# A change to a kernel

A Trainium2 kernel in raw Bass. Each change is traced through the code before it is run; then its result is given, and at the end why.

## The inputs

From the reference program:

~~~python
D_MODEL = 1024
BATCH = 1
SEQ = 512
DEPTH = 2
N_MIXERS = 2
N_A_LAYERS = (DEPTH + 1) // 2
N_B_LAYERS = DEPTH // 2
HEAD_DIM = 64
ATTN_SCALE = HEAD_DIM ** -0.5
A_DILATED = ((128, 1), (512, 4), (2048, 16))
A_N_GROUPS = 3
A_HEADS_PER_GROUP = D_MODEL // HEAD_DIM
A_HEADS = A_N_GROUPS * A_HEADS_PER_GROUP
A_GROUP_WIDTH = A_HEADS_PER_GROUP * HEAD_DIM
A_IN_COLS = A_N_GROUPS * 3 * A_GROUP_WIDTH
B_HEADS = D_MODEL // HEAD_DIM
B_WIDTH = B_HEADS * HEAD_DIM
B_IN_COLS = 3 * B_WIDTH + B_HEADS
Q_BLOCK = 128
REL_BUCKETS = 32
REL_MAX_DIST = 2048
N_GROUPS = 4
EXPERTS_PER_GROUP = 4
N_EXPERTS = N_GROUPS * EXPERTS_PER_GROUP
EXPERT_FF = D_MODEL // 4
TOP_K_IN_GROUP = 2
EPS = 1e-6
NEG_INF = -1e30
DEPTH_2 = 1
SSM_WIDTH = D_MODEL // 2
SSM_GROUP_SIZE = 16
SSM_GROUPS = SSM_WIDTH // SSM_GROUP_SIZE
SSM_STATE = 64
DT_MIN = 1e-3
DT_MAX = 1e-1
POOL_WIDTH = D_MODEL // 2
POOL_WINDOWS = (2, 4, 8, 16)
POOL_GROUPS = len(POOL_WINDOWS)
_drawn_inputs = setup_inputs
def setup_inputs(seed=0):
    out = dict(first_inputs(seed))
    for name, value in second_inputs(seed + 1).items():
        if name != "x":
            out[name + "_2"] = value
    return out
def setup_inputs(seed=0):
    import zlib
    import numpy as np
    out = dict(_drawn_inputs(seed))
    spreads = {}
    factors = {'norm_mix': 8.0,
     'norm_ffn': 4.099,
     'rel_bias': 4.679,
     'a_q_norm': 8.0,
     'a_k_norm': 8.0,
     'b_f_bias': 8.0,
     'b_q_norm': 8.0,
     'b_k_norm': 8.0,
     'router_group_b': 8.0,
     'router_expert_b': 8.0,
     'b_in_2': 40.01,
     'ssm_log_dt_2': 46.904,
     'ssm_lam_re_2': 64.0,
     'ssm_lam_im_2': 44.152,
     'ssm_b_re_2': 62.744,
     'ssm_b_im_2': 64.0,
     'ssm_c_re_2': 62.552,
     'ssm_c_im_2': 63.672,
     'ssm_b_glu_2': 64.0,
     'norm_g_2': 8.0,
     'ssm_d_2': 2.771,
     'ssm_w_glu_2': 7.877,
     'pool_scale_2': 8.0}
    for name, (base, spread) in spreads.items():
        noise = np.random.default_rng([zlib.crc32(name.encode()), seed]).standard_normal(out[name].shape)
        drawn = base * np.exp(spread * noise) if base else spread * noise
        out[name] = __import__('jax').numpy.asarray(drawn.astype(out[name].dtype))
    for name, factor in factors.items():
        out[name] = (out[name] * factor).astype(out[name].dtype)
    return out
~~~

## The kernel

This version passes the check below. Parts that the changes do not touch are left out, as marked.

~~~python
from contextlib import ExitStack
import numpy as np
import concourse.bass as bass
from concourse import mybir
F32 = mybir.dt.float32
F32R = mybir.dt.float32r
ALU = mybir.AluOpType
ACT = mybir.ActivationFunctionType
AX = mybir.AxisListType.X
P = 128
SEQ = 512
D = 1024
KT = D // P
# ... lines 14 to 16 left out
PAIRS = HEADS // 2
GROUPS = 3
DILATION = (1, 4, 16)
N_EXP = 16
EPG = 4
FF = D // 4
EPS = 1e-6
# ... lines 24 to 27 left out
ARENA = 23616
# ... lines 29 to 31 left out
SG = 32
SC = 16
SP_ = 64
ST = SG * SP_ // P
CH = 8
NCH = SEQ // CH
ADA_AFTER = ((1, 1, 0), (2, 1, 1), (2, 1, 1))
POOL_WINDOWS = (2, 4, 8, 16)
COLS = {}
def _columns():
    at = 0
# ... lines 43 to 50 left out
def weight_order():
    order = [("w_ada0", n) for n in range(16)]
# ... lines 53 to 60 left out
    def moe(layer):
        def expert(e):
            return [(f"w_{x}{layer}", 2 * e + n) for n in range(2) for x in ("gate", "up")]
        found = []
        for e in range(N_EXP):
            found += expert(e)
            if e % EPG == 0 and e:
                found += [(f"w_down{layer}", KT * (e // EPG - 1) + n) for n in range(KT)]
        return found + [(f"w_down{layer}", KT * 3 + n) for n in range(KT)]
    order += moe(0)
# ... lines 71 to 78 stand in the diff
    def __init__(self, sem):
        self.sem, self.count, self.steps, self.reached = sem, 0, [], {}
    def wait(self, marks):
        for mark in marks:
            if mark is None:
                continue
            sem, value = mark
            if self.reached.get(sem.name, 0) < value:
                self.reached[sem.name] = value
                self.steps.append((None, (sem, value), {}, None))
    def do(self, instruction, *args, after=(), signal=True, **kw):
        self.wait(after)
        if not signal:
            self.steps.append((instruction, args, kw, None))
            return None
        self.count += 1
        self.steps.append((instruction, args, kw, (self.sem, 1)))
        return (self.sem, self.count)
    def last(self):
        return (self.sem, self.count) if self.count else None
    def play(self, engine):
        for instruction, args, kw, inc in self.steps:
# ... lines 101 to 104 left out
            else:
                instruction(*args, **kw).then_inc(*inc)
class Rotation:
    def __init__(self, tiles):
        self.tiles, self.users, self.n = tiles, [[] for _ in tiles], -1
    def take(self):
        self.n += 1
        i = self.n % len(self.tiles)
        users, self.users[i] = self.users[i], []
        return i, self.tiles[i], users
    def used(self, i, *marks):
        self.users[i] += marks
def build(nc, a, out):
    ctx = ExitStack()
    with ctx:
        def sb(name, shape, dt=F32):
            return ctx.enter_context(nc.sbuf_tensor(name, shape, dt))
        def sem(name):
            return ctx.enter_context(nc.semaphore(name))
        bank = [ctx.enter_context(nc.psum_tensor(f"bank{i}", [P, 512], F32)) for i in range(8)]
        pe, act, dve, pool = (Lane(sem(f"{n}_done")) for n in ("pe", "act", "dve", "pool"))
        sp = Lane(sem("sp_unused"))
        V, S, T, G = nc.vector, nc.scalar, nc.tensor, nc.gpsimd
        dma_count = {}
        def dma(lane, engine, dst, src, s, after=()):
            lane.wait(after)
            dma_count[s.name] = dma_count.get(s.name, 0) + 16
            lane.steps.append((engine.dma_start, (dst, src), {}, (s, 16)))
            return (s, dma_count[s.name])
        def everything():
            return [lane.last() for lane in (pe, act, dve, pool)]
        def phase():
            marks = everything()
            for lane in (pe, act, dve, pool):
                lane.wait(marks)
        mul, add, sub = ALU.mult, ALU.add, ALU.subtract
        x = sb("x", [P, KT, SEQ])
        h_high = sb("h_high", [P, KT, SEQ], F32R)
        h_low = sb("h_low", [P, KT, SEQ], F32R)
# ... lines 144 to 146 left out
        slot_sem = [sem(f"slot{i}_loaded") for i in range(SLOTS)]
# ... lines 148 to 154 left out
        eps = sb("eps", [P, 1])
        gain = sb("gain", [P, 4])
        rs = sb("rs", [P, SEQ])
# ... lines 158 to 161 left out
        edge = sb("edge", [P, 4, 16])
        sq = Rotation([sb(f"sq{i}", [P, SEQ]) for i in range(2)])
        vals = Rotation([sb(f"val{i}", [P, SEQ]) for i in range(2)])
        arena = sb("arena", [P, ARENA])
        arena_at = nc.sbuf_base - 4 * ARENA
# ... lines 167 to 173 left out
        def cut(at, shape):
            n = int(np.prod(shape))
            assert at + n <= ARENA, (at, n)
            names = "abcd"[:len(shape)]
            v = arena[:, at:at + n]
            if len(shape) > 1:
                v = v.rearrange(f"p ({' '.join(names)}) -> p {' '.join(names)}",
                                **{k: s for k, s in zip(names, shape)})
            return v
        def col(name, i=0, n=1):
            return cols[:, COLS[name][0] + i:COLS[name][0] + i + n]
        s_cols, s_const, s_x, s_bias, s_scratch, s_out = (sem(n) for n in (
            "columns_loaded", "constants_loaded", "x_loaded", "bias_rows", "scratch_moved", "out_stored"))
        cols_in = dma(sp, nc.sync, cols[:, :], a["cols"], s_cols)
        for dst, src in ((ident, "ident"), (halves, "halves"), (ones, "ones")):
# ... lines 189 to 191 left out
        order = weight_order()
# ... lines 193 to 229 left out
        def matmuls(steps, after):
            pe.wait(after)
            for n, (o, w, m, start, stop) in enumerate(steps):
                mark = pe.do(T.matmul, o, w, m, start=start, stop=stop, signal=n == len(steps) - 1)
            return mark
        def transposes(steps, after):
            pe.wait(after)
            for n, (o, i) in enumerate(steps):
                mark = pe.do(T.transpose, o, i, ident[:i.shape[0], :i.shape[0]], signal=n == len(steps) - 1)
            return mark
        class Unit:
# ... lines 241 to 249 left out
            def times(self, o, moving, after=(), cols=range(KT), first=True, last=True, final=True):
                pe.wait([self.ready, *after])
                steps = []
                for n, k in enumerate(cols):
                    high, low, mark = moving(n)
                    pe.wait([mark])
# ... lines 256 to 265 left out
        def halve(value, high, low, after, dst_free=(), engine=None):
            m = act.do(S.activation, high, value, ACT.Copy, after=[*after, *dst_free])
            lane, e = engine or (dve, V)
            return lane.do(e.tensor_tensor, low, value, high.bitcast(F32), sub, after=[m, *dst_free])
        eps_set = dve.do(V.memset, eps[:, :], EPS)
# ... lines 271 to 280 left out
        def ada_unit(layer, unit, banks, products=ada_prod, multiplier=(pool, G)):
# ... lines 282 to 315 left out
        def inverse_root(width, summed):
            logged = act.do(S.activation, rs[:, :], bank[2][:, :], ACT.Ln, bias=eps[:, :],
                            scale=1.0 / width, after=[summed, eps_set, *rs_free])
            norm_free[:] = [logged]
            return act.do(S.activation, rs[:, :], rs[:, :], ACT.Exp, scale=-0.5, after=[logged])
        def ln_and_exp():
            act.do(S.preload_act_table_set, "natural_log_exp_and_others", signal=False)
        class Norm:
            def __init__(self):
                self.waiting, self.n = None, 0
            def feed(self, k, mark):
                i, tile, users = sq.take()
                squared = act.do(S.activation, tile[:, :], x[:, k, :], ACT.Square, after=[mark, *users])
                self.sum_up()
                self.waiting = (i, tile, squared)
            def sum_up(self):
                if self.waiting:
                    i, tile, squared = self.waiting
                    self.summed = matmuls([(bank[2][:, :], ones[:, :], tile[:, :], self.n == 0,
                                            self.n == KT - 1)], [squared, const_in, *norm_free])
                    sq.used(i, self.summed)
                    self.n += 1
# ... lines 338 to 346 stand in the diff
                    split_next()
                found = []
# ... lines 349 to 363 left out
        norm_free, rs_free = [], []
# ... lines 365 to 581 left out
                def step(*args, after=()):
                    return dve.do(V.tensor_tensor, *args, after=[dve.last(), *after])
# ... lines 584 to 680 left out
        def project_out(name, x_gate, src, banks, started=()):
# ... lines 682 to 698 left out
        but2 = [bank[i] for i in (0, 1, 3, 4, 5, 6, 7)]
# ... lines 700 to 704 left out
        for dst, src in ((onehot, "onehot"), (masked, "masked"), (rel, "rel_bias")):
# ... lines 706 to 720 left out
        s_table = sem("bias_tile_loaded")
        sums = Norm()
# ... lines 723 to 733 left out
        stored = dma(pool, G, diag_dram, diag, s_bias, [diag_done])
# ... lines 735 to 741 left out
        src, started = attend(0, [(g, f) for f in range(PAIRS) for g in range(GROUPS)], h_in, more_ada)
        attended = everything()
        sums = project_out("w_out0", lambda n: mod[:, 0, 16 + n:17 + n], src, Rotation(but01), started)
# ... lines 745 to 751 stand in the diff
            first = cut(at + 180, [4])
            lg = cut(at + 192, [TB, 20])
            small = {n: cut(at + 272 + 16 * i, [TB, 4]) for i, n in enumerate(
                ("ge", "oh", "es", "oh1", "oh2", "tmp"))}
            one = {n: cut(at + 400 + 4 * i, [TB]) for i, n in enumerate(
                ("gmax", "gsum", "gw", "best", "m1", "m2", "w1", "w2"))}
            quad = cut(at + 448, [TB, 4, 4])
# ... lines 759 to 765 stand in the diff
                router_in = dma(pool, G, dst, src, s_router, attended)
            h_in = modulated(layer, 1, "norm_ffn", sums, [router_in])
# ... lines 768 to 770 left out
            def router_logits():
                pe.wait([rl])
                for k in range(KT):
                    high, low, mark = h_in[k]
                    pe.wait([mark])
# ... lines 776 to 842 left out
            def gated(e, parts):
# ... lines 844 to 849 left out
                for n, (si, st, m) in enumerate(parts):
                    m = dve.do(V.tensor_tensor, st, st, rb[:, :], mul, after=[spread_, m])
                    banks.used(ri, m)
                    high, low = (t[side][:, at + n, :] for t in (hid_high, hid_low))
# ... lines 854 to 856 left out
            def down(q):
                for n in range(KT):
# ... lines 859 to 861 left out
                    m = dve.do(V.scalar_tensor_tensor, x[:, n, :], b[:, :], mod[:, layer, 40 + n:41 + n],
                               x[:, n, :], mul, add, after=[done])
# ... lines 864 to 869 stand in the diff
                first_ = products(e, 0)
                if e == 0:
# ... lines 872 to 877 stand in the diff
                if e == 1:
# ... lines 879 to 886 stand in the diff
            return sums
        sums = moe(0, sums)
        s_f = sem("forget_loaded")
# ... lines 890 to 894 left out
        def forget():
            i, b, users = tr_banks.take()
            pe.wait([f_in, *users])
            for k in range(KT):
                high, low, mark = h_in[k]
                pe.wait([mark])
# ... lines 901 to 940 left out
                    decay_rows(4 + 4 * (c == 0) * (n == 1) + 8 * (c == 1) * (n == 1) + e)
# ... lines 942 to 981 stand in the diff
            c(V.scalar_tensor_tensor, par["r"], par["k"], -c1, par["ang"], mul, add)
# ... lines 983 to 1025 stand in the diff
            c(V.tensor_tensor, ca_re[:, :, n, :], t16a, t16b, sub)
# ... lines 1027 to 1050 stand in the diff
                    s_, rows = g // 2, slice(SP_ * (g % 2), SP_ * (g % 2) + SP_)
                    o = b[0:SC, P * j:P * j + P]
# ... lines 1053 to 1076 stand in the diff
            src = b[:, :]
            if permuted:
                src = src.rearrange("p (c i) -> p i c", i=CH)
                dst = dst.rearrange("p (i c) -> p i c", i=CH)
# ... lines 1081 to 1158 stand in the diff
                    g = 2 * sx + e
                    rows = slice(SP_ * e, SP_ * e + SP_)
                    o = b[:, NCH * s_:NCH * s_ + NCH]
                    steps.append((o, toep[:, g, :], u_chunks[:, g, :], True, False))
                    steps.append((o, ca_re[rows, sx, 1:, :].rearrange("p n c -> p (n c)"),
# ... lines 1164 to 1231 stand in the diff
            for j in range(2):
                i, b, users = banks2.take()
                done = unit.times(b[:, :], lambda k: ya_in[k], users, range(4 * j, 4 * j + 4),
                                  final=j == 1)
                m = act.do(S.activation, ta[:, 2 * u + j, :], b[:, :], ACT.Sigmoid,
# ... lines 1237 to 1254 stand in the diff
            for name, src, gate in (("w_branch_a", ya_in, ga), ("w_branch_b", yb_in, gb)):
                unit = Unit(name, u)
                for j in range(2):
                    n = 2 * u + j
# ... lines 1259 to 1265 stand in the diff
                n = 2 * u + j
                m = pool.do(G.tensor_tensor, ga[:, n, :], ga[:, n, :], gb[:, n, :], add,
# ... lines 1268 to 1274 stand in the diff
                       mul, mul, after=[inverse])
            stored = dma(act, S, out[:, k, :], x[:, k, :], s_out, [m])
        act.wait([stored, x_in])
        block = ctx.enter_context(nc.Block())
        @block.sync
        def _(engine):
            sp.play(engine)
        @block.tensor
        def _(engine):
            pe.play(engine)
        @block.scalar
        def _(engine):
# ... lines 1287 to 1346 left out
    edge = np.ones((P, 4, 16), np.float32)
    for n, win in enumerate(POOL_WINDOWS):
# ... lines 1349 to 1351 left out
    for layer in range(2):
# ... lines 1353 to 1384 left out
    for name, shape in (("diag_scratch", [16, 704]), ("tap_scratch", [SC, SG, P]),
                        ("u_scratch", [P, 4, CH, NCH]), ("y_scratch", [P, SG, NCH])):
# ... lines 1387 to 1392 left out
~~~

## The check

Each version is built for the chip and then run in the instruction-level simulator with its race detector on. The run must end, and the outputs must be finite and agree with the reference within bounds. A version can fail by a data race, a semaphore race, a deadlock, NaN or inf, wrong values, a read of memory that it has not written, or a refusal by the build. The simulator fills memory that was never written with NaN and refuses most reads of bytes that still belong to an earlier tile.

## Change 1, to the kernel above

~~~diff
--- before.py
+++ after.py
@@ -71,8 +71,9 @@
     order += [("w_in1", c * PAIRS + f) for f in range(PAIRS) for c in range(3)]
     order += [("w_out1", n) for n in range(KT)]
     order += moe(1)
-    order += [("w_in2", n) for n in range(32)]
+    order += [("w_in2", n) for n in (*range(8), *range(12, 16), *range(8, 12), *range(16, 26))]
     order += [("w_glu", n) for n in range(2)]
+    order += [("w_in2", n) for n in range(26, 32)]
     order += [(name, n) for n in range(4) for name in ("w_branch_a", "w_branch_b")]
     return order + [("w_out2", n) for n in range(KT)]
 class Lane:
@@ -338,9 +339,11 @@
                     self.waiting = None
             def scale(self):
                 self.sum_up()
-                ln_and_exp()
                 assert self.n == KT
-                return inverse_root(D, self.summed)
+                rooted = act.do(S.activation, rs[:, :], bank[2][:, :], ACT.Sqrt, bias=eps[:, :],
+                                scale=1.0 / D, after=[self.summed, eps_set, *rs_free])
+                norm_free[:] = [rooted]
+                return dve.do(V.reciprocal, rs[:, :], rs[:, :], after=[rooted])
             def apply(self, weight, shift, after, h_free=()):
                 inverse = self.scale()
                 while split_n[1] - sum(x is not None for x in splits[:used_n[0]]) < 2:
@@ -745,7 +748,7 @@
         w_router_high = sb("w_router_high", [P, KT, 20], F32R)
         w_router_low = sb("w_router_low", [P, KT, 20], F32R)
         moe_done = []
-        def moe(layer, sums, beside=()):
+        def moe(layer, sums, beside=lambda turn_, banks: None):
             at = 0
             router_w = cut(at, [KT, 20])
             router_b = cut(at + 160, [20])
@@ -759,7 +762,7 @@
             gates = cut(at + 512, [TB, N_EXP])
             gate_t = cut(at + 576, [SEQ])[0:16, :]
             router_rows = cut(at + 1088, [SEQ])[0:20, :]
-            silu = Rotation([cut(at + 1600 + 512 * i, [SEQ]) for i in range(6)])
+            silu = Rotation([cut(at + 1600 + 512 * i, [SEQ]) for i in range(5)])
             s_router = sem(f"router{layer}_loaded")
             for dst, src in ((router_w, a[f"w_router{layer}"]), (router_b, a[f"b_router{layer}"]),
                              (first, a["first"])):
@@ -864,6 +867,7 @@
                     banks.used(i, m)
                     if q == 3:
                         sums.feed(n, m)
+                        beside(2 * N_EXP + n, banks)
                 hid_free[q % 2] = [done]
             parts = {}
             for e in range(N_EXP):
@@ -872,6 +876,7 @@
                     logits_in = router_logits()
                 if e > 1:
                     gated(e - 1, parts.pop(e - 1))
+                beside(2 * e, banks)
                 parts[e] = [first_, products(e, 1)]
                 if e == 0:
                     gates_ready[0] = route(logits_in)
@@ -879,8 +884,7 @@
                     gated(0, parts.pop(0))
                 if e % EPG == 0 and e:
                     down(e // EPG - 1)
-                for work in beside:
-                    work(e)
+                beside(2 * e + 1, banks)
             gated(N_EXP - 1, parts.pop(N_EXP - 1))
             down(3)
             moe_done[:] = everything()
@@ -942,40 +946,50 @@
         src, started = attend(1, [(0, f) for f in range(PAIRS)], h_in, more_decay)
         attended = everything()
         sums = project_out("w_out1", lambda n: mod[:, 1, 16 + n:17 + n], src, Rotation(but01), started)
-        sums = moe(1, sums)
-        phase()
-        at = [0]
-        def take(*shape):
-            v = cut(at[0], list(shape))
-            at[0] += int(np.prod(shape))
-            return v
-        ua, za, ub, zb = (take(4, SEQ) for _ in range(4))
-        ga, gb = cut(8192, [8, SEQ]), cut(12288, [8, SEQ])
-        ca_re, ca_im = take(ST, 9, SC), take(ST, 9, SC)
-        toep = take(SG, P)
-        bt = toep.rearrange("p (r s) n -> p r s n", r=2)
-        bt_re, bt_im = bt[:, 0], bt[:, 1]
-        par = {n: take(ST) for n in ("dt", "mag", "ang", "k", "r", "cos", "sin", "are", "aim", "den",
-                                     "nre", "t1", "t2", "cre", "cim", "half_pi", "mag8")}
-        pw_re, pw_im = take(9, ST), take(9, ST)
-        work = at[0]
-        s_ssm = sem("ssm_loaded")
-        bre_t, bim_t, cre_t, cim_t = (take(ST, SC) for _ in range(4))
-        for dst, src in ((bre_t, "b_re"), (bim_t, "b_im"), (cre_t, "c_re"), (cim_t, "c_im")):
-            ssm_in = dma(pool, G, dst, a[src], s_ssm)
+        def placed(at, *shapes):
+            found = []
+            for shape in shapes:
+                found.append(cut(at, list(shape)))
+                at += int(np.prod(shape))
+            return found
+        names = ("dt", "mag", "ang", "k", "r", "cos", "sin", "are", "aim", "den", "nre", "t1", "t2", "cre",
+                 "cim", "mag8")
+        par = dict(zip(names, placed(4160, *[(ST,)] * len(names))))
+        pw_re, pw_im = placed(4432, (9, ST), (9, ST))
+        bb_re, bb_im, cre_t, cim_t, bre_t, bim_t = placed(4720, *[(ST, SC)] * 6)
+        ba_re, ba_im = placed(6720, *[(ST, CH, SC)] * 2)
+        ca_re, ca_im = placed(10816, *[(ST, 9, SC)] * 2)
+        t16a, t16b = placed(1088, *[(ST, SC)] * 2)
+        taps = cut(0, [SG, P])[0:16, :]
+        s_ssm, s_taps = sem("ssm_loaded"), sem("taps_moved")
+        tap_dram = a["tap_scratch"]
+        lre, lim = col("lam_re", 0, ST), col("lam_im", 0, ST)
         def c(fn, *args, after=(), **kw):
             return dve.do(fn, *args, after=[dve.last(), *after], **kw)
-        m = act.do(S.activation, par["dt"], col("log_dt", 0, ST), ACT.Exp)
-        c(V.tensor_tensor, par["mag"], par["dt"], col("lam_re", 0, ST), mul, after=[m])
-        m = c(V.tensor_tensor, par["ang"], par["dt"], col("lam_im", 0, ST), mul)
-        mag_done = act.do(S.activation, par["mag"], par["mag"], ACT.Exp, after=[m])
+        def cmul(out_re, out_im, xre, xim, yre, yim, t1, t2):
+            c(V.tensor_tensor, t1, xre, yre, mul)
+            c(V.tensor_tensor, t2, xim, yim, mul)
+            c(V.tensor_tensor, out_re, t1, t2, sub)
+            c(V.tensor_tensor, t1, xre, yim, mul)
+            c(V.tensor_tensor, t2, xim, yre, mul)
+            return c(V.tensor_tensor, out_im, t1, t2, add)
+        def over_c(v):
+            return v.unsqueeze(2).broadcast_to([P, ST, SC])
+        ssm = {}
+        def load_parameters():
+            for dst, src in ((bre_t, "b_re"), (bim_t, "b_im"), (cre_t, "c_re"), (cim_t, "c_im")):
+                ssm["in"] = dma(pool, G, dst, a[src], s_ssm, attended)
+            m = act.do(S.activation, par["dt"], col("log_dt", 0, ST), ACT.Exp, after=attended)
+            c(V.tensor_tensor, par["mag"], par["dt"], col("lam_re", 0, ST), mul, after=[m])
+            m = c(V.tensor_tensor, par["ang"], par["dt"], col("lam_im", 0, ST), mul)
+            ssm["mag"] = act.do(S.activation, par["mag"], par["mag"], ACT.Exp, after=[m])
         MAGIC = 1.5 * 2.0 ** 23
         two_pi = 2 * np.pi
         c1 = float(np.float32(6.28125))
         c2 = float(np.float32(np.floor((two_pi - c1) * 2 ** 22) / 2 ** 22))
         c3 = float(two_pi - c1 - c2)
         PI = float(np.nextafter(np.float32(np.pi), np.float32(0)))
-        for name, turn_, shift in (("sin", 0.0, 0.0), ("cos", 0.25, np.pi / 2)):
+        def reduced_angle(turn_, shift):
             c(V.tensor_scalar, par["k"], par["ang"], float(1 / two_pi), turn_, mul, add)
             c(V.tensor_scalar, par["k"], par["k"], MAGIC, None, add)
             c(V.tensor_scalar, par["k"], par["k"], -MAGIC, None, add)
@@ -983,43 +997,44 @@
             c(V.scalar_tensor_tensor, par["r"], par["k"], -c2, par["r"], mul, add)
             c(V.scalar_tensor_tensor, par["r"], par["k"], -c3, par["r"], mul, add)
             c(V.tensor_scalar, par["r"], par["r"], float(shift), PI, add, ALU.min)
-            m = c(V.tensor_scalar, par["r"], par["r"], -PI, None, ALU.max)
-            m = act.do(S.activation, par[name], par["r"], ACT.Sin, after=[m])
-            dve.wait([m])
-        c(V.tensor_tensor, par["are"], par["mag"], par["cos"], mul, after=[mag_done])
-        c(V.tensor_tensor, par["aim"], par["mag"], par["sin"], mul)
-        lre, lim = col("lam_re", 0, ST), col("lam_im", 0, ST)
-        c(V.tensor_tensor, par["t1"], lre, lre, mul)
-        c(V.tensor_tensor, par["t2"], lim, lim, mul)
-        c(V.tensor_tensor, par["den"], par["t1"], par["t2"], add)
-        c(V.reciprocal, par["den"], par["den"])
-        c(V.tensor_scalar, par["nre"], par["are"], -1.0, None, add)
-        for name, x1, y1, x2, y2, op in (("cre", "nre", lre, "aim", lim, add),
-                                         ("cim", "aim", lre, "nre", lim, sub)):
-            c(V.tensor_tensor, par["t1"], par[x1], y1, mul)
-            c(V.tensor_tensor, par["t2"], par[x2], y2, mul)
-            c(V.tensor_tensor, par["t1"], par["t1"], par["t2"], op)
-            c(V.tensor_tensor, par[name], par["t1"], par["den"], mul)
-        def cmul(out_re, out_im, xre, xim, yre, yim, t1, t2, lane=c, after=()):
-            lane(V.tensor_tensor, t1, xre, yre, mul, after=after)
-            lane(V.tensor_tensor, t2, xim, yim, mul)
-            lane(V.tensor_tensor, out_re, t1, t2, sub)
-            lane(V.tensor_tensor, t1, xre, yim, mul)
-            lane(V.tensor_tensor, t2, xim, yre, mul)
-            return lane(V.tensor_tensor, out_im, t1, t2, add)
-        c(V.memset, pw_re[:, 0, :], 1.0)
-        c(V.memset, pw_im[:, 0, :], 0.0)
-        for n in range(1, CH + 1):
+            return c(V.tensor_scalar, par["r"], par["r"], -PI, None, ALU.max)
+        def sine():
+            m = reduced_angle(0.0, 0.0)
+            ssm["sin"] = act.do(S.activation, par["sin"], par["r"], ACT.Sin, after=[m])
+        def cosine():
+            dve.wait([ssm["sin"]])
+            m = reduced_angle(0.25, np.pi / 2)
+            ssm["cos"] = act.do(S.activation, par["cos"], par["r"], ACT.Sin, after=[m])
+        def transition():
+            c(V.tensor_tensor, par["are"], par["mag"], par["cos"], mul, after=[ssm["mag"], ssm["cos"]])
+            c(V.tensor_tensor, par["aim"], par["mag"], par["sin"], mul)
+            c(V.tensor_tensor, par["t1"], lre, lre, mul)
+            c(V.tensor_tensor, par["t2"], lim, lim, mul)
+            c(V.tensor_tensor, par["den"], par["t1"], par["t2"], add)
+            c(V.reciprocal, par["den"], par["den"])
+            c(V.tensor_scalar, par["nre"], par["are"], -1.0, None, add)
+        def input_factor():
+            for name, x1, y1, x2, y2, op in (("cre", "nre", lre, "aim", lim, add),
+                                             ("cim", "aim", lre, "nre", lim, sub)):
+                c(V.tensor_tensor, par["t1"], par[x1], y1, mul)
+                c(V.tensor_tensor, par["t2"], par[x2], y2, mul)
+                c(V.tensor_tensor, par["t1"], par["t1"], par["t2"], op)
+                c(V.tensor_tensor, par[name], par["t1"], par["den"], mul)
+            c(V.memset, pw_re[:, 0, :], 1.0)
+            c(V.memset, pw_im[:, 0, :], 0.0)
+        def power(n):
             cmul(pw_re[:, n, :], pw_im[:, n, :], pw_re[:, n - 1, :], pw_im[:, n - 1, :],
                  par["are"], par["aim"], par["t1"], par["t2"])
-        bb_re, bb_im = take(ST, SC), take(ST, SC)
-        ba_re, ba_im = take(ST, CH, SC), take(ST, CH, SC)
-        t16a, t16b = cut(0, [ST, SC]), cut(256, [ST, SC])
-        def over_c(v):
-            return v.unsqueeze(2).broadcast_to([P, ST, SC])
-        cmul(bb_re, bb_im, over_c(par["cre"]), over_c(par["cim"]), bre_t, bim_t, t16a, t16b,
-             after=[ssm_in])
-        for n in range(CH + 1):
+        def input_weights():
+            dve.wait([ssm["in"]])
+            cmul(bb_re, bb_im, over_c(par["cre"]), over_c(par["cim"]), bre_t, bim_t, t16a, t16b)
+        squared = [(par["cos"], par["sin"])]
+        def square(n):
+            dst = (par["are"], par["aim"]) if n % 2 == 0 else (par["cre"], par["cim"])
+            cmul(*dst, *squared[-1], *squared[-1], par["t1"], par["t2"])
+            squared.append(dst)
+            c(V.tensor_tensor, par["mag8"], *([par["mag8" if n else "mag"]] * 2), mul)
+        def output_weights(n):
             pr, pi = over_c(pw_re[:, n, :]), over_c(pw_im[:, n, :])
             c(V.tensor_tensor, t16a, pr, cre_t, mul)
             c(V.tensor_tensor, t16b, pi, cim_t, mul)
@@ -1027,24 +1042,13 @@
             c(V.tensor_tensor, t16a, pr, cim_t, mul)
             c(V.tensor_tensor, t16b, pi, cre_t, mul)
             c(V.tensor_tensor, t16a, t16a, t16b, add)
-            ca_done = c(V.tensor_scalar, ca_im[:, :, n, :], t16a, -1.0, None, mul)
-            if n < CH:
-                ba_done = cmul(ba_re[:, :, CH - 1 - n, :], ba_im[:, :, CH - 1 - n, :], pr, pi,
-                               bb_re, bb_im, t16a, t16b)
-        r = Rotation(but2)
-        for src, dst in ((ba_re, bt_re), (ba_im, bt_im)):
-            for q in range(0, ST, 4):
-                i, b, users = r.take()
-                done = transposes([(b[:, P * j:P * j + P],
-                                    src[:, q + j, :, :].rearrange("p n c -> p (n c)"))
-                                   for j in range(4)], [ba_done, *users])
-                m = act.do(S.activation, dst[:, q:q + 4, :].rearrange("p s n -> p (s n)"), b[:, :],
-                           ACT.Copy, after=[done])
-                r.used(i, m)
-        taps = cut(2048, [SG, P])[0:16, :]
-        for q in range(SG // 4):
+            ssm["ca"] = c(V.tensor_scalar, ca_im[:, :, n, :], t16a, -1.0, None, mul)
+        def delayed_inputs(n):
+            ssm["ba"] = cmul(ba_re[:, :, CH - 1 - n, :], ba_im[:, :, CH - 1 - n, :],
+                             over_c(pw_re[:, n, :]), over_c(pw_im[:, n, :]), bb_re, bb_im, t16a, t16b)
+        def tap_rows(q, banks):
             for par_ in range(2):
-                i, b, users = r.take()
+                i, b, users = banks.take()
                 steps = []
                 for j in range(2):
                     g = 4 * q + 2 * j + par_
@@ -1053,24 +1057,56 @@
                     for n, (bb, ca) in enumerate(((bb_re, ca_re), (bb_im, ca_im))):
                         steps.append((o, bb[rows, s_, :], ca[rows, s_, 0:CH, :].rearrange("p n c -> p (n c)"),
                                       n == 0, n == 1))
-                done = matmuls(steps, [ca_done, *users])
+                done = matmuls(steps, [ssm["ca"], *users])
                 taps_in = act.do(S.activation, taps[:, 4 * q + par_:4 * q + par_ + 3:2, :],
                                  b[0:SC, 0:256].rearrange("p (j n) -> p j n", j=2), ACT.Copy,
-                                 after=[done, ca_done, ba_done])
-                r.used(i, taps_in)
-        s_taps = sem("taps_moved")
-        tap_dram = a["tap_scratch"]
-        stored = dma(pool, G, tap_dram, taps, s_taps, [taps_in])
-        phase()
-        pool.wait([stored])
-        act.wait([stored])
-        dve.wait([stored])
-        taps_stored = stored
-        at[0] = work
-        w_re, w_im, s_re, s_im = (take(ST, NCH) for _ in range(4))
-        u_chunks = take(SG, NCH)
-        rot_im, rot_re, tw1, tw2 = (cut(4096 + 1024 * i, [ST, NCH]) for i in range(4))
+                                 after=[done, ssm["ba"], ssm["experts"]])
+                banks.used(i, taps_in)
+            if q == SG // 4 - 1:
+                ssm["taps"] = dma(pool, G, tap_dram, taps, s_taps, [taps_in])
+        first_steps = [load_parameters, sine, cosine, transition, input_factor,
+                       *[lambda n=n: power(n) for n in range(1, CH + 1)], input_weights,
+                       *[lambda n=n: square(n) for n in range(3)]]
+        last_steps = [step for n in range(CH + 1) for step in
+                      ((lambda n=n: output_weights(n)), (lambda n=n: delayed_inputs(n)))][:-1]
+        def ssm_beside(turn_, banks):
+            if turn_ < 25:
+                if turn_ >= 4 and first_steps:
+                    first_steps.pop(0)()
+                return
+            if turn_ < 32:
+                assert not first_steps
+                for step in last_steps[:3]:
+                    step()
+                del last_steps[:3]
+                return
+            assert not last_steps
+            if turn_ == 32:
+                ssm["experts"] = pool.last()
+            tap_rows(turn_ - 32, banks)
+        sums = moe(1, sums, ssm_beside)
+        ua, za = placed(0, *[(4, SEQ)] * 2)
+        ub = cut(4432, [4, SEQ])
+        rot_re, rot_im, tw1, tw2 = placed(4432, *[(ST, NCH)] * 4)
+        win_a, win_b = placed(6480, (SEQ,), (SEQ,))
+        u_chunks = cut(8528, [SG, NCH])
+        ya = cut(8528, [4, SEQ])
+        ga, gb = placed(10816, (8, SEQ), (8, SEQ))
+        toep = cut(15424, [SG, P])
+        bt = toep.rearrange("p (r s) n -> p r s n", r=2)
+        bt_re, bt_im = bt[:, 0], bt[:, 1]
+        pool_w = cut(19008, [4, P])
+        w_re, w_im, s_re, s_im = placed(19520, *[(ST, NCH)] * 4)
+        y_sb = cut(19520, [SG, NCH])
+        ta, tc_ = placed(19520, *[(4, SEQ)] * 2)
+        tb_ = cut(4432, [4, SEQ])
+        ya_high, ya_low = (nc.alloc_sbuf_tensor_at(f"ya_{name}", [P, 4, SEQ], F32R, offset=arena_at + 4 * at)
+                           for name, at in (("high", 0), ("low", 6480)))
+        s_u, s_y, s_pool = sem("u_moved"), sem("y_moved"), sem("pool_loaded")
         h_in = sums.apply(lambda k: col("norm_g", k), None, [])
+        banks2 = Rotation([bank[i] for i in (0, 1, 3, 4)])
+        banks2.users = [list(moe_done) for _ in banks2.users]
+        taps_stored = ssm["taps"]
         def project_in(n, dst, func, permuted=False, after=()):
             i, b, users = banks2.take()
             done = linear("w_in2", n, lambda k: h_in[k], b[:, :], users)
@@ -1081,78 +1117,95 @@
             m = act.do(S.activation, dst, src, func, bias=col("b_in", n), after=[done, *after])
             banks2.used(i, m)
             return m
-        banks2 = Rotation([bank[i] for i in (0, 1, 3, 4)])
-        ua_in = [project_in(n, ua[:, n, :], ACT.Identity, True) for n in range(4)]
-        s_u = sem("u_moved")
+        r = Rotation([bank[i] for i in (5, 6, 7)])
+        r.users = [list(moe_done) for _ in r.users]
+        ua_in = []
+        for n in range(4):
+            ua_in.append(project_in(n, ua[:, n, :], ACT.Identity, True, [taps_stored]))
+            src, dst = ((ba_re, bt_re), (ba_im, bt_im))[n // 2]
+            for q in (8 * (n % 2), 8 * (n % 2) + 4):
+                i, b, users = r.take()
+                turned = transposes([(b[:, P * j:P * j + P],
+                                      src[:, q + j, :, :].rearrange("p n c -> p (n c)"))
+                                     for j in range(4)], [ssm["ba"], *users])
+                m = act.do(S.activation, dst[:, q:q + 4, :].rearrange("p s n -> p (s n)"), b[:, :],
+                           ACT.Copy, after=[turned])
+                r.used(i, m)
+        bt_in = m
         u_dram = a["u_scratch"]
         stored = dma(pool, G, u_dram, ua.rearrange("p t (i c) -> p t i c", i=CH), s_u, ua_in)
         view = u_dram.rearrange("(e c) t i n -> i c t e n", c=SC)
         for i in range(CH):
             for t in range(4):
                 u_in = dma(pool, G, u_chunks[SC * i:SC * i + SC, 8 * t:8 * t + 8, :], view[i][:, t], s_u,
-                           [stored])
-        t1, t2 = par["t1"], par["t2"]
-        srcs = (par["cos"], par["sin"])
-        for n in range(3):
-            dst = (par["are"], par["aim"]) if n % 2 == 0 else (par["cre"], par["cim"])
-            cmul(dst[0], dst[1], srcs[0], srcs[1], srcs[0], srcs[1], t1, t2)
-            srcs = dst
-        c(V.tensor_tensor, par["mag8"], par["mag"], par["mag"], mul)
-        c(V.tensor_tensor, par["mag8"], par["mag8"], par["mag8"], mul)
-        c(V.tensor_tensor, par["mag8"], par["mag8"], par["mag8"], mul)
-        c(V.memset, rot_re[:, :, 0], 1.0)
+                           [stored, turned])
+        c(V.memset, rot_re[:, :, 0], 1.0, after=[turned])
         c(V.memset, rot_im[:, :, 0], 0.0)
-        n = 1
-        step_ = srcs
+        n, step_ = 1, squared[-1]
         alt = [(par["cre"], par["cim"]), (par["nre"], par["den"])]
+        za_in = []
         while n < NCH:
             bc = [v.unsqueeze(2).broadcast_to([P, ST, n]) for v in step_]
             cmul(rot_re[:, :, n:2 * n], rot_im[:, :, n:2 * n], rot_re[:, :, 0:n], rot_im[:, :, 0:n],
                  bc[0], bc[1], tw1[:, :, 0:n], tw2[:, :, 0:n])
             nxt = alt[0] if step_[0] is not alt[0][0] else alt[1]
-            cmul(nxt[0], nxt[1], step_[0], step_[1], step_[0], step_[1], t1, t2)
+            cmul(nxt[0], nxt[1], step_[0], step_[1], step_[0], step_[1], par["t1"], par["t2"])
             step_ = nxt
             n *= 2
-        za_in = [project_in(4 + n, za[:, n, :], ACT.Identity, True) for n in range(4)]
-        for dst, turned, bks in ((w_re, bt_re, (0, 1, 3, 4)), (w_im, bt_im, (5, 6, 7, 2))):
+            if len(za_in) < 4:
+                t = len(za_in)
+                za_in.append(project_in(4 + t, za[:, t, :], ACT.Identity, True, [taps_stored]))
+        r = Rotation([bank[i] for i in (5, 6, 7, 2)])
+        r.users = [[bt_in, *norm_free] for _ in r.users]
+        for dst, turned_b in ((w_re, bt_re), (w_im, bt_im)):
             for q in range(4):
-                b = bank[bks[q]]
-                steps = [(b[:, P * s_:P * s_ + P], turned[:, 4 * q + s_, :],
+                bi, b, users = r.take()
+                steps = [(b[:, P * s_:P * s_ + P], turned_b[:, 4 * q + s_, :],
                           u_chunks[:, 8 * q + 2 * s_:8 * q + 2 * s_ + 2, :], True, True) for s_ in range(4)]
-                done = matmuls(steps, [u_in, *everything()[1:3]])
+                done = matmuls(steps, [u_in, bt_in, *users])
                 for e in range(2):
                     rows_ = slice(SP_ * e, SP_ * e + SP_)
                     w_done = act.do(S.activation, dst[rows_, 4 * q:4 * q + 4, :],
                                     b[rows_, :].rearrange("p (s e n) -> p s e n", s=4, e=2)[:, :, e, :],
                                     ACT.Copy, after=[done])
-        banks2.users = [[w_done] for _ in banks2.users]
+                r.used(bi, w_done)
         norm_free[:] = [w_done]
         toep_clear = pool.do(G.memset, toep, 0.0, after=[done])
         for i in range(CH):
             toep_in = dma(pool, G, toep[SC * i:SC * i + SC, :, SC * i:P],
                           tap_dram[:, :, 0:P - SC * i], s_taps, [taps_stored, toep_clear])
+        pool_in = dma(pool, G, edge[:, :, :], a["edge"], s_pool)
+        zb, zb_users, zb_in = [], [], []
+        for rotation in (sq, sq, vals, vals):
+            i, tile, users = rotation.take()
+            zb.append(tile[:, :])
+            zb_users.append((rotation, i, users))
+        def gate_in(t):
+            zb_in.append(project_in(12 + t, zb[t], ACT.Identity, after=zb_users[t][2]))
         c(V.tensor_tensor, tw1, w_re, rot_re, mul, after=[w_done])
         c(V.tensor_tensor, tw2, w_im, rot_im, mul)
         c(V.tensor_tensor, s_re, tw1, tw2, add)
         c(V.tensor_tensor, tw1, w_im, rot_re, mul)
         c(V.tensor_tensor, tw2, w_re, rot_im, mul)
         turned_back = c(V.tensor_tensor, s_im, tw1, tw2, sub)
+        gate_in(0)
         for s_ in range(ST):
             for dst, src in ((w_re, s_re), (w_im, s_im)):
                 scanned = dve.do(V.tensor_tensor_scan, dst[:, s_, :],
                                  par["mag8"][:, s_:s_ + 1].broadcast_to([P, NCH]), src[:, s_, :], 0.0,
                                  mul, add, after=[turned_back])
+            if s_ == ST // 2:
+                gate_in(1)
+        gate_in(2)
         c(V.memset, s_re[:, :, 0], 0.0)
         c(V.memset, s_im[:, :, 0], 0.0)
         L = NCH - 1
         s_done = cmul(s_re[:, :, 1:], s_im[:, :, 1:], w_re[:, :, 0:L], w_im[:, :, 0:L],
                       rot_re[:, :, 0:L], rot_im[:, :, 0:L], tw1[:, :, 0:L], tw2[:, :, 0:L])
-        ub_in = [project_in(8 + n, ub[:, n, :], ACT.Identity, after=[s_done]) for n in range(4)]
-        zb_in = [project_in(12 + n, zb[:, n, :], ACT.Identity) for n in range(4)]
-        y_sb = cut(work, [SG, NCH])
+        gate_in(3)
         for half in range(2):
             for e in range(2):
-                b = (bank[5], bank[6], bank[7], bank[2])[2 * half + e]
+                bi, b, users = r.take()
                 steps = []
                 for s_ in range(8):
                     sx = 8 * half + s_
@@ -1164,68 +1217,56 @@
                                   s_re[rows, sx, :], False, False))
                     steps.append((o, ca_im[rows, sx, 1:, :].rearrange("p n c -> p (n c)"),
                                   s_im[rows, sx, :], False, True))
-                done = matmuls(steps, [s_done, toep_in, u_in, act.last(), dve.last()])
+                done = matmuls(steps, [s_done, toep_in, u_in, *users])
                 y_out = act.do(S.activation, y_sb[:, 16 * half + e:16 * half + 16:2, :],
                                b[:, :].rearrange("p (s n) -> p s n", s=8), ACT.Copy, after=[done])
-        s_y = sem("y_moved")
+                r.used(bi, y_out)
+        norm_free[:] = [y_out]
         y_dram = a["y_scratch"]
         stored = dma(pool, G, y_dram, y_sb, s_y, [y_out])
-        ya = cut(work + 4096, [4, SEQ])
         yv = y_dram.rearrange("(i c) (t e) n -> t e c i n", c=SC, e=8)
         for t in range(4):
             for e in range(8):
                 y_in = dma(pool, G, ya[SC * e:SC * e + SC, t, :].rearrange("p (i n) -> p i n", i=CH),
-                           yv[t, e], s_y, [stored, s_done])
-        for n in range(8):
-            ga_in = project_in(16 + n, ga[:, n, :], ACT.Sigmoid)
-        ta, tb_, tc_ = (cut(n, [4, SEQ]) for n in (work, 4096, work + 2048))
-        sums_a, sums_b = (cut(12288 + 2048 * n, [4, SEQ]) for n in range(2))
-        pool_w = cut(16384, [4, P])
-        pooled = []
-        s_cnt = sem("pool_loaded")
-        dma(pool, G, edge[:, :, :], a["edge"], s_cnt)
-        pool_in = dma(pool, G, pool_w, a["pool_w"], s_cnt, [done])
-        for gi, win in enumerate(POOL_WINDOWS):
-            cur, span, flip = ub[:, gi, :], 1, 0
+                           yv[t, e], s_y, [stored])
+        pool_in = dma(pool, G, pool_w, a["pool_w"], s_pool, [done])
+        ub_in = [project_in(8 + n, ub[:, n, :], ACT.Identity, after=[s_done]) for n in range(4)]
+        def window_means(gi):
+            win, cur, span, flip = POOL_WINDOWS[gi], ub[:, gi, :], 1, 0
             while span < win:
-                dst = (sums_a if flip == 0 else sums_b)[:, gi, :]
-                m1 = c(V.tensor_tensor, dst[:, span:], cur[:, span:], cur[:, 0:SEQ - span], add,
-                       after=[*ub_in, y_out])
+                dst = (win_a, win_b)[flip]
+                c(V.tensor_tensor, dst[:, span:], cur[:, span:], cur[:, 0:SEQ - span], add,
+                  after=[ub_in[gi], y_out])
                 c(V.tensor_copy, dst[:, 0:span], cur[:, 0:span])
                 cur, span, flip = dst, 2 * span, 1 - flip
-            m = c(V.tensor_tensor, cur[:, 0:16], cur[:, 0:16], edge[:, gi, :], mul, after=[pool_in])
-            pooled.append(c(V.scalar_tensor_tensor, tc_[:, gi, :], cur, 1.0 / win, ub[:, gi, :], mul, sub))
-        for n in range(8):
-            gb_in = project_in(24 + n, gb[:, n, :], ACT.Sigmoid, after=[pooled[-1]])
-        phase()
-        dve.wait([y_in])
-        act.wait([y_in])
-        all_ = lambda v: v.rearrange("p t n -> p (t n)")
-        for t in range(4):
-            c(V.scalar_tensor_tensor, ya[:, t, :], ua[:, t, :], col("ssm_d", t), ya[:, t, :], mul, add)
+            c(V.tensor_tensor, cur[:, 0:16], cur[:, 0:16], edge[:, gi, :], mul, after=[pool_in])
+            return c(V.scalar_tensor_tensor, tc_[:, gi, :], cur, 1.0 / win, ub[:, gi, :], mul, sub)
+        pooled = []
+        for n in range(4):
+            ga_in = project_in(16 + n, ga[:, n, :], ACT.Sigmoid)
+            pooled.append(window_means(n))
+        def gelu(t):
+            c(V.scalar_tensor_tensor, ya[:, t, :], ua[:, t, :], col("ssm_d", t), ya[:, t, :], mul, add,
+              after=[y_in])
             c(V.tensor_tensor, ta[:, t, :], ya[:, t, :], ya[:, t, :], mul)
             c(V.tensor_tensor, ta[:, t, :], ta[:, t, :], ya[:, t, :], mul)
             m = c(V.scalar_tensor_tensor, ta[:, t, :], ta[:, t, :], 0.044715, ya[:, t, :], mul, add)
-            m = act.do(S.activation, ta[:, t, :], ta[:, t, :], ACT.Tanh,
-                       scale=float(np.sqrt(2 / np.pi)), after=[m])
+            return act.do(S.activation, ta[:, t, :], ta[:, t, :], ACT.Tanh,
+                          scale=float(np.sqrt(2 / np.pi)), after=[m])
+        def gelu_end(t, m):
             c(V.tensor_scalar, ta[:, t, :], ta[:, t, :], 1.0, 0.5, add, mul, after=[m])
-            gelu_done = c(V.tensor_tensor, ya[:, t, :], ta[:, t, :], ya[:, t, :], mul)
-        banks2 = Rotation(bank)
-        def silu_times(dst, zsrc, t, after, **kw):
-            m = act.do(S.activation, tb_[:, t, :], zsrc[:, t, :], ACT.Sigmoid, after=after)
-            c(V.tensor_tensor, tb_[:, t, :], tb_[:, t, :], zsrc[:, t, :], mul, after=[m])
-            return c(V.tensor_tensor, dst[:, t, :], dst[:, t, :], tb_[:, t, :], mul)
-        for gi in range(4):
-            i, b, users = banks2.take()
-            done = matmuls([(b[:, :], pool_w[:, gi, :], tc_[:, gi, :], True, True)],
-                           [*pooled, pool_in, *users])
-            m = act.do(S.activation, tc_[:, gi, :], b[:, :], ACT.Copy, scale=col("pool_scale", gi),
-                       after=[done])
-            banks2.used(i, m)
-            dve.wait([m])
-            yb_ready = silu_times(tc_, zb, gi, [])
-        ya_in = [(h_high[:, t, :], h_low[:, t, :],
-                  halve(ya[:, t, :], h_high[:, t, :], h_low[:, t, :], [gelu_done])) for t in range(4)]
+            m = c(V.tensor_tensor, ya[:, t, :], ta[:, t, :], ya[:, t, :], mul)
+            return (ya_high[:, t, :], ya_low[:, t, :],
+                    halve(ya[:, t, :], ya_high[:, t, :], ya_low[:, t, :], [m, pooled[-1]]))
+        ya_in, tanh_done = [], None
+        for n in range(4):
+            ga_in = project_in(20 + n, ga[:, 4 + n, :], ACT.Sigmoid)
+            if n:
+                ya_in.append(gelu_end(n - 1, tanh_done))
+            tanh_done = gelu(n)
+        gb_in = project_in(24, gb[:, 0, :], ACT.Sigmoid)
+        ya_in.append(gelu_end(3, tanh_done))
+        gb_in = project_in(25, gb[:, 1, :], ACT.Sigmoid)
         glu = []
         for u in range(2):
             unit = Unit("w_glu", u)
@@ -1237,18 +1278,41 @@
                            bias=col("b_glu", 2 * u + j), after=[done])
                 banks2.used(i, m)
                 glu.append(m)
-        for t in range(4):
-            m = act.do(S.activation, tb_[:, t, :], za[:, t, :], ACT.Sigmoid, after=[yb_ready])
+        glu_read = done
+        def mixed_pool(gi):
+            i, b, users = banks2.take()
+            done = matmuls([(b[:, :], pool_w[:, gi, :], tc_[:, gi, :], True, True)],
+                           [pooled[gi], pool_in, *users])
+            m = act.do(S.activation, tc_[:, gi, :], b[:, :], ACT.Copy, scale=col("pool_scale", gi),
+                       after=[done])
+            banks2.used(i, m)
+            m2 = act.do(S.activation, tb_[:, gi, :], zb[gi], ACT.Sigmoid, after=[pooled[-1], zb_in[gi]])
+            c(V.tensor_tensor, tb_[:, gi, :], tb_[:, gi, :], zb[gi], mul, after=[m, m2])
+            m = c(V.tensor_tensor, tc_[:, gi, :], tc_[:, gi, :], tb_[:, gi, :], mul)
+            rotation, i, _ = zb_users[gi]
+            rotation.used(i, m)
+            return m
+        def gated_y(t):
+            m = act.do(S.activation, tb_[:, t, :], za[:, t, :], ACT.Sigmoid, after=[yb_ready[t]])
             c(V.tensor_tensor, tb_[:, t, :], tb_[:, t, :], za[:, t, :], mul, after=[m])
             c(V.tensor_tensor, tb_[:, t, :], tb_[:, t, :], ta[:, t, :], mul, after=glu)
-            ya_ready = c(V.tensor_tensor, ua[:, t, :].rearrange("p (n i) -> p i n", i=CH),
-                         ya[:, t, :].rearrange("p (i n) -> p i n", i=CH),
-                         tb_[:, t, :].rearrange("p (i n) -> p i n", i=CH), mul)
+            return c(V.tensor_tensor, ua[:, t, :].rearrange("p (n i) -> p i n", i=CH),
+                     ya[:, t, :].rearrange("p (i n) -> p i n", i=CH),
+                     tb_[:, t, :].rearrange("p (i n) -> p i n", i=CH), mul, after=[glu_read])
+        yb_ready, ya_ready = [], []
+        for n in range(2, 8):
+            gb_in = project_in(24 + n, gb[:, n, :], ACT.Sigmoid)
+            if n < 6:
+                yb_ready.append(mixed_pool(n - 2))
+            if n > 3:
+                ya_ready.append(gated_y(n - 4))
+        projected = pe.last()
         ya_in = [(h_high[:, t, :], h_low[:, t, :],
-                  halve(ua[:, t, :], h_high[:, t, :], h_low[:, t, :], [ya_ready, *glu])) for t in range(4)]
+                  halve(ua[:, t, :], h_high[:, t, :], h_low[:, t, :], [ya_ready[t], projected]))
+                 for t in range(4)]
         yb_in = [(h_high[:, 4 + t, :], h_low[:, 4 + t, :],
-                  halve(tc_[:, t, :], h_high[:, 4 + t, :], h_low[:, 4 + t, :], [yb_ready])) for t in range(4)]
-        phase()
+                  halve(tc_[:, t, :], h_high[:, 4 + t, :], h_low[:, 4 + t, :], [yb_ready[t], projected]))
+                 for t in range(4)]
         merged = []
         for u in range(4):
             done_u = {}
@@ -1259,7 +1323,8 @@
                     i, b, users = banks2.take()
                     done = unit.times(b[:, :], lambda k: src[k], users, range(4 * j, 4 * j + 4),
                                       final=j == 1)
-                    m = dve.do(V.tensor_tensor, gate[:, n, :], gate[:, n, :], b[:, :], mul, after=[done])
+                    m = dve.do(V.tensor_tensor, gate[:, n, :], gate[:, n, :], b[:, :], mul,
+                               after=[done, gb_in])
                     banks2.used(i, m)
                     done_u[name, j] = m
             for j in range(2):
@@ -1268,7 +1333,9 @@
                             after=[done_u["w_branch_a", j], done_u["w_branch_b", j]])
                 m = halve(ga[:, n, :], merged_high[:, n, :], merged_low[:, n, :], [m])
                 merged.append((merged_high[:, n, :], merged_low[:, n, :], m))
-        sums = project_out("w_out2", None, lambda k: merged[k], Rotation(but2))
+        banks3 = Rotation(but2)
+        banks3.users = [[done_u["w_branch_b", 1], glu[-1], y_out] for _ in banks3.users]
+        sums = project_out("w_out2", None, lambda k: merged[k], banks3)
         inverse = sums.scale()
         for k in range(KT):
             m = dve.do(V.scalar_tensor_tensor, x[:, k, :], x[:, k, :], col("final_g", k), rs[:, :],
~~~

### Trace

1. Hunks in order.
- Weight order: `w_in2` becomes 0..7, 12..15, 8..11, 16..25, then `w_glu` 0, 1, then 26..31.
- `Norm.scale`: Ln/Exp becomes ACT `Sqrt` plus DVE `reciprocal` on `rs`.
- `moe`: `beside(turn_, banks)` is called between expert parts; `silu` goes from 6 tiles to 5.
- SSM set-up moves into layer 1's MoE: `par`, `pw_*`, `bb_*`, `ba_*`, `ca_*`, `t16*`, `taps`, semaphores `s_ssm`, `s_taps`.
- Projections, scan, pooling, gelu and glu get new arena places and bank rotations; several `phase()` calls go.
- Branch products add `gb_in`; `w_out2` gets `banks3` with explicit users.

2. Does the weight order match use? Units are taken as ua 0..3, then za 4..7 in the first four trips of `while n < NCH` (n = 1, 2, 4, 8), gates 12..15, ub 8..11, ga 16..23, gb 24, 25, glu 0, 1, gb 26..31. This equals the new list.

3. Norm. `rooted` waits for `self.summed`, `eps_set` and `rs_free`. `reciprocal` waits for `rooted`, and its DVE mark is returned as `inverse`. Bank 2 is freed by `rooted`, its only reader here. The in-place step is legal fp32 in SBUF. The Trainium skill's page on ScalarE says a back-end pass normally inserts the table load, so dropping the preload here costs time at most.

4. Step counts. `first_steps` has 5 + 8 + 1 + 3 = 17 entries, consumed at turns 4..20, so the assertion at 25 holds. `last_steps` has 18 - 1 = 17 entries and turns 25..31 can take 21. `down(3)` calls turns 32..39, giving q = 0..7; q = 7 stores the taps. Layer 0's default does nothing.

5. Silu slots. At e = 1, expert 0's two parts and expert 1's two parts are pending before `gated(0, ...)`: four. For e > 1, `gated(e - 1)` precedes the second product, so three. Five tiles suffice if a part holds one tile, as `for n, (si, st, m)` shows; `products` itself is left out.

6. MoE-time places: silu 1600..4160, `par` 4160..4416, `pw` 4432..4720, six 256-float tensors 4720..6256, `ba` 6720..10816, `ca` 10816..15424. `t16a/b` is 1088..1600, on top of `router_rows`. Can `input_weights` at turn 17 hit a live router row? Routing at e = 0 feeds the gates, and `gated(0)` at e = 1 multiplies by the spread gate rows on DVE, so this use is over. Where `hid_high` and `hid_low` lie is left out; this cannot be checked.

7. Does loading overtake attention reads? `attended` predates `project_out`. The ACT and DVE writes follow squares and residual updates that waited for the projection. The pool DMA at turn 4 follows expert 0's work, but the engine passed to its `halve` is left out, as is the place of `src`; this rests on unseen lines.

8. Values. `cosine` waits for `ssm["sin"]` before overwriting `r`; `transition` waits for the later cosine mark. `square` goes cos/sin to are/aim, to cre/cim, to are/aim, never in place, after the powers and `input_weights` used the old values. `mag8` is mag squared three times, mag to the 8th. The rotation loop then alternates cre and nre/den, starting from are.

9. Taps occupy 0..4096 on rows 0..15, over silu and `t16`. ACT writes them after tap matmuls that waited for `ssm["ca"]`, the last `t16` use, and PE had by then issued `down(3)` n = 0, which waited for all hidden tiles. `ssm["experts"]` adds the pool side. Each tap bank keeps one parity of g, so row tiles 0 and 64 do not share a bank.

10. Removed `phase()` before `sums.apply`: h tiles are rewritten while expert products read them? The write needs `inverse`, hence the last norm matmul. The skill's tensor page says MATMULs start and complete in program order, so all product reads are over.

11. First projections. ua 0..2048 and za 2048..4096 are written after `taps_stored`. `toep` 15424..19520 receives bt after `turned`. `rot`/`tw` 4432..8528 and `u_chunks` 8528..10576 lie over pw, bb and ba; the memset and the DMAs wait for the last `turned`, and PE read bb earlier. `r` on 5, 6, 7 starts with `moe_done`; the later `r` adds bank 2 with `norm_free` and `bt_in`.

12. Tap semaphore: 16 for the store, then eight loads to 144. The pool waits for 16 before issuing the loads, so no load can help satisfy the wait for 16. `y_in` waits for all 33 increments of `s_y`. `pool_in` is 32 when first waited for, and covers both loads.

13. Scan and output. w and s fill 19520..23616. `toep_clear` waits for the w matmuls' `done`. y matmuls wait for `s_done`, `toep_in`, `u_in` and bank users. `y_sb` lies over w, which DVE finished reading by `s_done`. `pool_w` 19008..19520 overlaps the end of toep and waits for `done` of the last y matmuls; `project_in` keeps its own local `done`, so the outer name is right.

14. Overlays. ub over rot waits for `s_done`. `tc_` over s waits for `y_out`. `ta` over `y_sb` follows `y_in`, whose loads waited for the store. gb ends at 19008, clear of `pool_w`. `tb_` over ub waits for `pooled[-1]`.

15. Is `ya_high` at 0..2048 written while ua is needed? Tile t overlaps ua tile t only. `gelu(t)` reads ua before the `m` on which `halve` waits. `ya_low` at 6480..8528 overlaps `win_a` and `win_b`, and waits for `pooled[-1]`. `gated_y` rewrites ua after `glu_read`. Closed.

16. zb uses both sq and both vals tiles, with old users passed to `gate_in` and `rotation.used(i, m)` after the last read. `gated_y(0)` comes at n = 4, when `yb_ready[0]` exists; t = 3 comes at n = 7. The new h tiles wait for `projected`, taken after unit 31.

17. End. Gate products wait for `gb_in`, the last ACT gate. A merged tile follows branch matmuls that waited for the h copies, so ua, `tc_` and `tb_` are dead; the place of `merged_high` is left out. `banks3` waits for the last DVE gate product, `glu[-1]` and `y_out`, covering 0, 1, 3, 4 and 5, 6, 7; bank 2 uses `norm_free = [y_out]`.

18. No printed line gives a fault. The riskiest new access is `ya_high` over ua, closed by `halve(..., [m, pooled[-1]])` and `after=[glu_read]`. What remains open is the unseen placement of the hidden, merged and attention-output tensors. The forecast is a pass.

Verdict before the run: it passes the check (chance of passing: 77 in 100).

### Result

The version passed the check.

## Why change 1 passed

A near version failed with a data race:

~~~text
PsumBankConflict: PSUM bank conflict (core 0): PE WRITE(bank0) and the earlier DVE READ(bank0) both use PSUM bank 0, partitions 0-31, and nothing orders them: the earlier instruction is DVE instruction #2373 and engine PE is only synchronized with DVE instructions through #2372.
Prior Instruction I-19782 : DVE TensorTensor wait:S[pe_done]>=1180 out=[dt.float32@arena_set+13888:[[23616, 128], [1, 512]]] in=[dt.float32@arena_set+13888:[[23616, 128], [1, 512]], dt.float32@bank0_set:[[512, 128], [1, 512]]] op=AluOpType.mult  update:S[dve_done]++1
[cut]
~~~

From that version to this one:

~~~diff
--- before.py
+++ after.py
@@ -1334,5 +1334,7 @@
                 m = halve(ga[:, n, :], merged_high[:, n, :], merged_low[:, n, :], [m])
                 merged.append((merged_high[:, n, :], merged_low[:, n, :], m))
-        sums = project_out("w_out2", None, lambda k: merged[k], Rotation(but2))
+        banks3 = Rotation(but2)
+        banks3.users = [[done_u["w_branch_b", 1], glu[-1], y_out] for _ in banks3.users]
+        sums = project_out("w_out2", None, lambda k: merged[k], banks3)
         inverse = sums.scale()
         for k in range(KT):
~~~

The easiest place to break is the hand-over of PSUM banks from `banks2` to `w_out2`. A fresh `Rotation(but2)` has empty user lists, so its first takes make PE wait for no earlier reader. In the near version DVE #2373 multiplies the arena slice at 13888 by bank 0. `ga` starts at 10816, and 13888 - 10816 = 3072 = 6 × 512, so this is the gate product of tile 6, the first of `u` = 3. PE was ordered only through DVE #2372 when it wrote bank 0.

The rule, from the message and the Trainium skill's PSUM page, is that two engines on one bank and quadrant must be ordered. `banks3.users` supplies that order: `done_u["w_branch_b", 1]` is the last gate product, and DVE's counter reaching it covers #2373 and the other products on banks 0, 1, 3 and 4. `y_out` covers banks 5, 6, 7, and `norm_free[:] = [y_out]` covers bank 2.

The kernel before the change also used `Rotation(but2)`. There `banks2 = Rotation(bank)` had eight banks: 4 pool takes, 4 glu takes and 16 branch takes put the `u` = 3 products on banks 4 to 7, and bank 0's last product was the first of `u` = 2. Later waits likely covered the rest; `project_out` is left out.

The trace in hindsight. The forecast was right. Step 17 decided it: it names the three marks and the banks they cover, which is the hand-over that failed in the near version. Step 18 ranks `ya_high` over `ua` as riskier, a judgement that the near run does not support. Steps 5, 6, 7, 9 and 17 rest partly on left-out lines: `products`, the places of `hid_high` and `merged_high`, the engine given to `halve`, and the waits in `down`. The pass settles those doubts for the simulator only; a chip was not run.

To carry over. When a change shrinks a PSUM bank rotation or removes a barrier before a new `Rotation` over the same banks, check that the new rotation starts with the last readers of each bank as users.
